# A change to a kernel

A Trainium2 kernel in Tile for eight cores. Each change is traced through the code before it is run; then its result is given, and at the end why.

## The inputs

From the reference program:

~~~python
D_MODEL = 2048
BATCH = 1
SEQ = 512
DEPTH = 1
GRID_W = 64
CTX_LEN = 256
D_MIX = D_MODEL
D_S5 = D_MIX // 2
D_CONV = D_MIX - D_S5
S5_GROUP = 16
S5_GROUPS = D_S5 // S5_GROUP
S5_STATE = 64
N_DIR = 2
CONV_WIDTH = 3
D_IN = 2 * D_S5 + 4 * D_CONV
DEEPNORM_ALPHA = (2.0 * DEPTH) ** 0.25
DEEPNORM_BETA = (8.0 * DEPTH) ** -0.25
LN_EPS = 1e-6
DT_MIN = 1e-3
DT_MAX = 1e-1
kernel_name = 'hybrid_s5_shortconv_deepnorm_dit'
_drawn_inputs = setup_float32
def setup_float32(seed: int = 0) -> dict:
    key = jax.random.key(0)
    ks = jax.random.split(key, 24)
    f32 = jnp.float32
    def nrm(k, shape, s):
        return s * jax.random.normal(k, shape, f32)
    s5_a = (DEPTH, N_DIR, S5_GROUPS, S5_STATE)
    s5_b = (DEPTH, N_DIR, S5_GROUPS, S5_STATE, S5_GROUP)
    s5_c = (DEPTH, N_DIR, S5_GROUPS, S5_GROUP, S5_STATE)
    n_idx = jnp.arange(S5_STATE, dtype=f32)
    return {
        'x': nrm(ks[0], (BATCH, SEQ, D_MODEL), 1.0),
        'c': nrm(ks[1], (BATCH, D_MODEL), 1.0),
        'ctx': nrm(ks[2], (BATCH, CTX_LEN, D_MODEL), 1.0),
        'c_ctx': nrm(ks[3], (D_MODEL,), 1.0),
        'w_ada': nrm(ks[4], (DEPTH, D_MODEL, 3 * D_MODEL), 0.5 * D_MODEL ** -0.5),
        'b_ada': nrm(ks[5], (DEPTH, 3 * D_MODEL), 0.02),
        'w_in': nrm(ks[6], (DEPTH, D_MODEL, D_IN), D_MODEL ** -0.5),
        's5_a_re': -0.5 + nrm(ks[7], s5_a, 0.01),
        's5_a_im': math.pi * n_idx + nrm(ks[8], s5_a, 0.01),
        's5_log_dt': jax.random.uniform(ks[9], (DEPTH, N_DIR, S5_GROUPS), f32,
                                        math.log(DT_MIN), math.log(DT_MAX)),
        's5_b_re': nrm(ks[10], s5_b, (2 * S5_GROUP) ** -0.5),
        's5_b_im': nrm(ks[11], s5_b, (2 * S5_GROUP) ** -0.5),
        's5_c_re': nrm(ks[12], s5_c, S5_STATE ** -0.5),
        's5_c_im': nrm(ks[13], s5_c, S5_STATE ** -0.5),
        's5_d': nrm(ks[14], (DEPTH, D_S5), 1.0),
        'w_glu': nrm(ks[15], (DEPTH, D_S5, D_S5), D_S5 ** -0.5),
        'b_glu': nrm(ks[16], (DEPTH, D_S5), 0.02),
        'conv_w': nrm(ks[17], (DEPTH, CONV_WIDTH, D_CONV), CONV_WIDTH ** -0.5),
        'conv_b': nrm(ks[18], (DEPTH, D_CONV), 0.02),
        'w_out': nrm(ks[19], (DEPTH, D_MIX, D_MODEL), DEEPNORM_BETA * D_MIX ** -0.5),
        'ln_g': 1.0 + nrm(ks[20], (DEPTH, D_MODEL), 0.02),
        'ln_b': nrm(ks[21], (DEPTH, D_MODEL), 0.02),
    }
def setup_float32(seed=0):
    import zlib
    import numpy as np
    out = dict(_drawn_inputs(seed))
    spreads = {}
    factors = {'ctx': 64.0,
     'c_ctx': 64.0,
     'b_ada': 6.986,
     's5_a_re': 64.0,
     's5_a_im': 64.0,
     's5_log_dt': 64.0,
     's5_b_re': 64.0,
     's5_b_im': 64.0,
     's5_c_re': 64.0,
     's5_c_im': 64.0,
     'w_glu': 6.407,
     'b_glu': 64.0,
     'conv_b': 32.255,
     'ln_g': 8.265,
     'ln_b': 7.949}
    for name, (base, spread) in spreads.items():
        noise = np.random.default_rng([zlib.crc32(name.encode()), seed]).standard_normal(out[name].shape)
        drawn = base * np.exp(spread * noise) if base else spread * noise
        out[name] = __import__('jax').numpy.asarray(drawn.astype(out[name].dtype))
    for name, factor in factors.items():
        out[name] = (out[name] * factor).astype(out[name].dtype)
    return out
def setup_inputs():
    return {k: jnp.asarray(v).astype(jnp.bfloat16) for k, v in setup_float32(0).items()}
~~~

## The kernel

This version passes the check below.

~~~python
import math
from concourse import mybir
import concourse.bass as bass
from concourse.masks import make_identity
from concourse.libnrt import (
    PhysicalAddress,
    get_dma_mask_from_physical,
    logical_to_physical_core_id,
)
from concourse.kernels.custom_comms.operand import DstId, remote_transfer
BF = mybir.dt.bfloat16
F32 = mybir.dt.float32
ALU = mybir.AluOpType
AF = mybir.ActivationFunctionType
AX = mybir.AxisListType
GROUPS = [list(range(8))]
ALPHA = 2.0 ** 0.25
EPS = 1e-6
MAGIC = 12582912.0
TWO_PI = 6.2831850
SH8 = ("core_a", "core_b", "hbm")
def input_shard_spec():
    return {
        "ctx": (None, SH8, None),
        "s5_a_re": (None, None, SH8, None),
        "s5_a_im": (None, None, SH8, None),
        "s5_log_dt": (None, None, SH8),
        "s5_b_re": (None, None, SH8, None, None),
        "s5_b_im": (None, None, SH8, None, None),
        "s5_c_re": (None, None, SH8, None, None),
        "s5_c_im": (None, None, SH8, None, None),
        "s5_d": (None, SH8),
        "w_glu": (None, None, SH8),
        "b_glu": (None, SH8),
        "conv_w": (None, None, SH8),
        "conv_b": (None, SH8),
        "w_out": (None, None, SH8),
        "ln_g": (None, SH8),
        "ln_b": (None, SH8),
    }
def kernel(tc, ins, outs):
    nc = tc.nc
    with (
        nc.allow_low_precision(reason="bf16 activations"),
        nc.allow_non_contiguous_dma(reason="parameter layouts"),
        tc.sbuf_pool(name="sb", bufs=1) as sb,
        tc.psum_pool(name="pm", bufs=2) as pm,
        tc.psum_pool(name="pb", bufs=1) as pb,
    ):
        _body(tc, nc, ins, outs[0], sb, pm, pb)
def _sync_dep(tc, later, earlier, why):
    tc.add_manual_dep(
        later.ins,
        earlier.ins.name,
        mybir.DependencyInfo(mybir.DependencyClass.Sync, mybir.DependencyReason.DATA),
        reason=why,
    )
def _body(tc, nc, ins, out, sb, pm, pb):
    def st(shape, dt, name, tag=None):
        return sb.tile(shape, dt, name=name, tag=tag or name)
    xg = [st([128, 8, 4, 96], BF, f"xg{i}") for i in range(4)]
    mall = st([128, 8, 4, 2], F32, "mall")
    Gall = st([128, 8, 512], BF, "Gall")
    Ocv = [st([128, 8, 256], BF, f"Ocv{i}") for i in range(2)]
    Os5 = [st([128, 8, 256], BF, f"Os5{i}") for i in range(2)]
    vall = [st([128, 8, 6], F32, f"vall{i}") for i in range(4)]
    shared = [t[:] for t in (*xg, mall, Gall, *Ocv, *Os5, *vall)]
    E = mybir.EngineType
    with (
        tc.collective(replica_groups=GROUPS, shared_outs=shared, sems=20) as cc,
        tc.manual_schedule(engines={E.PE, E.Activation, E.DVE, E.Pool, E.SP}),
    ):
        _inner(tc, nc, ins, out, sb, pm, pb, st, cc, xg, mall, Gall, Ocv, Os5, vall)
def _inner(tc, nc, ins, out, sb, pm, pb, st, cc, xg, mall, Gall, Ocv, Os5, vall):
    V, S, G, T = nc.vector, nc.scalar, nc.gpsimd, nc.tensor
    free = list(cc.sems)
    oall = [t[:].rearrange("p r k n -> p (r k n)")[:, 0:2048].rearrange("p (r c) -> p r c", r=8) for t in xg]
    HALVES = (slice(0, 8), slice(8, 16))
    NP = 9
    def bank(tag, shape, dt, name):
        return pb.tile(shape, dt, name=name, tag=tag)
    def tt(eng, out_, a, b, op):
        return eng.tensor_tensor(out_, a, b, op)
    def allgather(dst, src, pattern):
        recv = free.pop(0)
        inc = cc.remote_dma_broadcast_einops(dst, src, remote_sem=recv, repeat=pattern)
        trig = cc.triggers[-1]
        cc.wait_inc(recv, inc, acquire=[dst])
        return trig
    def send_to_first(parts):
        slots = [free.pop(0) for _ in parts]
        for arm in tc.SwitchCoreId([mybir.EngineType.Pool], n=256):
            first = arm.logical - arm.logical % 8
            def phys(r):
                return logical_to_physical_core_id(first + r, arm.node_id_4, trn_type="TRN2")
            me, rank, dst = arm.pa.phys, arm.logical % 8, phys(0)
            pa = PhysicalAddress.from_phys(dst)
            arrivals = sum(bin(get_dma_mask_from_physical(phys(r), dst)).count("1") for r in range(1, 8))
            for (n, pr), slot in zip(parts, slots):
                if rank != 0:
                    cc.remote_dma_fused([
                        remote_transfer(
                            dst_ids=[DstId(rid=pa.rid, pnc=pa.pnc)],
                            dma_engine_mask=get_dma_mask_from_physical(me, dst),
                            remote_sem=slot.sem, src=oall[n][pr, 0, :], dst=oall[n][pr, rank, :],
                        )
                    ])
                else:
                    cc.wait_inc(slot, arrivals, acquire=[oall[n][pr]])
    xs = st([96, 2048], BF, "xs")
    prow = st([22, 128], BF, "prow")
    ldt = st([8, 2], BF, "ldt")
    rows = st([32, 128], BF, "rows")
    barow = st([4, 128], BF, "barow")
    btr = st([16, 2, 64, 16], BF, "btr")
    cn = st([128, 2, 2, 64], BF, "cn")
    dcol = st([128, 1], BF, "dcol")
    wg = st([128, 8, 128], BF, "wg")
    wa = [st([128, 16, 256], BF, f"wa{s}") for s in range(2)]
    wu = st([128, 16, 128], BF, "w_u")
    wav = ins["w_ada"][0].rearrange("(k p) (s r c) -> p s k r c", p=128, s=3, r=8)
    w_in = ins["w_in"][0].rearrange("(k p) (s r c) -> p s k r c", p=128, s=6, r=8)
    bav = ins["b_ada"][0].rearrange("(s r b p) -> s r b p", s=3, r=8, b=2)
    xr = ins["x"][0].rearrange("(r t) d -> r t d", r=8)
    pid = nc.sync.partition_id()
    nc.scalar.dma_start(out=xs[0:32, :], in_=ins["ctx"][0])
    nc.scalar.dma_start(out=prow[0:8, :], in_=ins["s5_a_re"][0].rearrange("d (a b) p -> (d a) (b p)", b=2))
    nc.scalar.dma_start(out=prow[8:16, :], in_=ins["s5_a_im"][0].rearrange("d (a b) p -> (d a) (b p)", b=2))
    nc.scalar.dma_start(out=rows[0:16, :], in_=ins["c"][0].rearrange("(k p) -> k p", p=128))
    nc.scalar.dma_start(out=rows[16:32, :], in_=ins["c_ctx"][:].rearrange("(k p) -> k p", p=128))
    G.dma_start(out=ldt[:], in_=ins["s5_log_dt"][0].rearrange("d (a b) -> (d a) b", b=2))
    def slab_part(t, s, ks):
        return nc.sync.dma_start(
            out=t[:, ks, :], in_=w_in[:, s, ks, bass.ds(pid, 1), :].rearrange("p k r c -> p k (r c)")
        )
    def ada_part(s, dst, ks):
        return nc.sync.dma_start(
            out=dst[:, ks, :], in_=wav[:, s, ks, bass.ds(pid, 1), :].rearrange("p k r c -> p k (r c)")
        )
    slabs = {"zs": st([128, 16, 128], BF, "w_zs")}
    QUARTERS = [slice(4 * i, 4 * i + 4) for i in range(4)]
    nc.sync.dma_start(out=xs[32:96, :], in_=xr[bass.ds(pid, 1), :, :].rearrange("r t d -> (r t) d"))
    for ks in HALVES:
        ada_part(0, wa[0], ks)
    for s in range(2):
        nc.sync.dma_start(out=barow[2 * s : 2 * s + 2, :], in_=bav[s, bass.ds(pid, 1)].rearrange("r b p -> (r b) p"))
    for ks in HALVES:
        ada_part(1, wa[1], ks)
    slab_part(wu, 0, QUARTERS[0])
    for ri, nm in enumerate(("s5_c_re", "s5_c_im")):
        nc.sync.dma_start(out=cn[:, :, ri, :], in_=ins[nm][0].rearrange("d g h p -> (g h) d p"))
    for ri, nm in enumerate(("s5_b_re", "s5_b_im")):
        nc.sync.dma_start(out=btr[8 * ri : 8 * ri + 8], in_=ins[nm][0].rearrange("d (a b) p h -> (d a) b p h", b=2))
    warm = st([1, 1], F32, "warm")
    ident = st([128, 128], BF, "ident")
    make_identity(nc, ident[:])
    ramp = st([128, 96], F32, "ramp")
    G.iota(ramp[:], pattern=[[1, 96]], base=0, channel_multiplier=0,
           allow_small_or_imprecise_dtypes=True)
    mhalf = st([128, 4], F32, "mhalf")
    G.memset(mhalf[:], -0.5)
    qpi = st([128, 1], F32, "qpi")
    G.memset(qpi[:], 1.5707962)
    epsc = st([128, 1], F32, "epsc")
    G.memset(epsc[:], EPS)
    S.activation(warm[:], mhalf[0:1, 0:1], AF.Exp)
    pidx = st([128, 1], mybir.dt.int32, "pidx")
    G.iota(pidx[:], pattern=[[0, 1]], base=0, channel_multiplier=1)
    G.dma_start(out=dcol[:], in_=ins["s5_d"][0].rearrange("(p o) -> p o", o=1))
    G.dma_start(out=prow[16:19, :], in_=ins["conv_w"][0])
    G.dma_start(out=prow[19:20, :], in_=ins["conv_b"][:])
    G.dma_start(out=prow[20:21, :], in_=ins["b_glu"][:])
    R = st([128, 2, 8, 16, 16], BF, "R")
    Rv = [R[:, ri].rearrange("p (i d a) m h -> p d i a (m h)", i=2, d=2) for ri in range(2)]
    for ri in range(2):
        G.memset(Rv[ri][:, 0, :, :, 128:256], 0.0)
        G.memset(Rv[ri][:, 1, :, :, 0:128], 0.0)
    def uord(ap):
        return ap.rearrange("p (d i a) -> p i d a", d=2, i=2)
    def uview(ap):
        return ap.rearrange("p (i d a) -> p i d a", d=2, i=2)
    ldx = st([8, 2, 64], BF, "ldx")
    scol = st([128, 24], F32, "scol")
    are, aim = scol[:, 0:8], scol[:, 8:16]
    dt_ = st([128, 8], F32, "dt")
    zr = st([128, 8], F32, "zr")
    tau = st([128, 8], F32, "tau")
    rnd = st([128, 8], F32, "rnd")
    tau8 = st([128, 8], F32, "tau8")
    xa = st([128, 2, 8, NP + 1], F32, "xa")
    ya = st([128, 2, 8, NP + 1], F32, "ya")
    ek = st([128, 8, NP], F32, "ek")
    th = st([128, 8], F32, "th")
    sa = st([128, 2, 8, NP + 1], F32, "sa")
    def frac(x, r):
        V.tensor_scalar(r, x, MAGIC, None, ALU.add)
        V.tensor_scalar(r, r, MAGIC, None, ALU.subtract)
        tt(V, x, x, r, ALU.subtract)
    def negfrac(y, x):
        V.tensor_scalar(y, x, MAGIC, None, ALU.add)
        return V.scalar_tensor_tensor(y, y, MAGIC, x, ALU.subtract, ALU.subtract)
    perm = st([96, 96], BF, "perm")
    V.tensor_copy(perm[:, 0:32], ident[0:96, 31::-1])
    V.tensor_copy(perm[:, 32:96], ident[0:96, 95:31:-1])
    hmask = st([128, 16], F32, "hmask")
    V.tensor_reduce(hmask[:], ident[:].rearrange("p (g h) -> p h g", h=16), AX.X, ALU.add)
    V.tensor_scalar(pidx[:], pidx[:], 16, 4, ALU.bitwise_and, ALU.logical_shift_right)
    gmask = st([128, 2], F32, "gmask")
    V.tensor_copy(gmask[:, 1:2], pidx[:])
    V.tensor_scalar(gmask[:, 0:1], gmask[:, 1:2], -1.0, 1.0, ALU.mult, ALU.add)
    V.tensor_copy(ldx[:], ldt[:].unsqueeze(2).to_broadcast([8, 2, 64]))
    pps = bank("b0", [128, 24], BF, "pps")
    T.transpose(pps[:, 16:24], ldx[:].rearrange("a b p -> a (b p)"), ident[0:8, 0:8])
    T.transpose(pps[:, 0:16], prow[0:16, :], ident[0:16, 0:16])
    tps = bank("b2", [128, 32], BF, "tps")
    T.transpose(tps[:], rows[:], ident[0:32, 0:32])
    bst = st([96, 4, 6], F32, "bst")
    bap = bank("b1", [128, 4], BF, "bap")
    T.transpose(bap[:], barow[:], ident[0:4, 0:4])
    def row_stats(i):
        V.bn_stats(bst[:, i, :], xs[:, 512 * i : 512 * (i + 1)])
    cT = st([128, 32], F32, "cT")
    cth = st([128, 32], F32, "cth")
    sT = st([128, 16, 2], BF, "sT")
    for q in range(4):
        row_stats(q)
    mv = st([96, 2], F32, "mv")
    V.bn_aggr(mv[:], bst[:].rearrange("p a s -> p (a s)"))
    rstd = st([96, 1], F32, "rstd")
    V.tensor_scalar(rstd[:], mv[:, 1:2], EPS, None, ALU.add)
    tt(G, rstd[:], rstd[:], mhalf[0:96, 0:1], ALU.pow)
    V.tensor_copy(cT[:], tps[:])
    S.activation(cth[:], cT[:], AF.Tanh, scale=0.5)
    for x in (2, 0, 1):
        V.tensor_copy(uview(scol[:, 8 * x : 8 * x + 8]), uord(pps[:, 8 * x : 8 * x + 8]))
        if x == 2:
            S.activation(dt_[:], scol[:, 16:24], AF.Exp)
    xn = st([96, 2048], BF, "xn")
    nbias = st([96, 1], F32, "nbias")
    V.scalar_tensor_tensor(nbias[:], mv[:, 0:1], -1.0, rstd[:], ALU.mult, ALU.mult)
    V.tensor_scalar(xn[:, 0:1024], xs[:, 0:1024], mv[:, 0:1], rstd[:], ALU.subtract, ALU.mult)
    S.activation(xn[:, 1024:2048], xs[:, 1024:2048], AF.Identity, scale=rstd[:], bias=nbias[:])
    V.scalar_tensor_tensor(cth[:], cth[:], 1.0, cT[:], ALU.add, ALU.mult)
    V.tensor_scalar(sT[:].rearrange("p k w -> p w k"), cth[:].rearrange("p (w k) -> p w k", w=2), 0.5, None, ALU.mult)
    tt(V, zr[:], are, dt_[:], ALU.mult)
    tt(V, ek[:], zr[:].unsqueeze(2).to_broadcast([128, 8, NP]),
       ramp[:, 0:NP].unsqueeze(1).to_broadcast([128, 8, NP]), ALU.mult)
    S.activation(ek[:], ek[:], AF.Exp)
    S.activation(th[:], zr[:], AF.Tanh, scale=0.5)
    V.scalar_tensor_tensor(tau[:], aim, 1.0 / (2.0 * math.pi), dt_[:], ALU.mult, ALU.mult)
    bacol = st([128, 4], F32, "bacol")
    V.tensor_copy(bacol[:], bap[:])
    V.tensor_scalar(bacol[:, 2:4], bacol[:, 2:4], 1.0, None, ALU.add)
    S.activation(warm[:], mhalf[0:1, 0:1], AF.Sin)
    xT = st([128, 16, 96], BF, "xT")
    xtp = [bank(f"b{4 + half}", [128, 8, 96], BF, f"xtp{half}") for half in range(2)]
    mps = [bank(f"b{(3, 2)[b]}", [128, 2, 2], F32, f"mps{b}") for b in range(2)]
    def mods(s, ks):
        for b in range(2):
            for k in range(ks.start, ks.stop):
                T.matmul(mps[b][:, s, :], wa[s][:, k, 128 * b : 128 * b + 128], sT[:, k, :],
                         start=(k == 0), stop=(k == 15))
    for k in range(16):
        if k == 8:
            mods(0, slice(0, 16))
        T.transpose(xtp[k // 8][:, k % 8, :], xn[:, 128 * k : 128 * k + 128], ident[0:96, 0:96])
    V.tensor_copy(xT[:, 0:8, :], xtp[0][:])
    frac(tau[:], rnd[:])
    V.tensor_scalar(tau8[:], tau[:], 8.0, None, ALU.mult)
    frac(tau8[:], rnd[:])
    S.copy(xT[:, 8:16, :], xtp[1][:])
    def share_tokens(i):
        return allgather(xg[i][:].rearrange("p r k n -> p r (k n)"),
                         xT[:, 4 * i : 4 * i + 4, :].rearrange("p k n -> p (k n)"), "R p c -> S p R c")
    trig = [share_tokens(0)]
    xr2 = st([128, 8, 96], F32, "xr2")
    yr = st([128, 8, 96], F32, "yr")
    tt(G, xr2[:], tau8[:].unsqueeze(2).to_broadcast([128, 8, 96]),
       ramp[:].unsqueeze(1).to_broadcast([128, 8, 96]), ALU.mult)
    G.tensor_scalar(yr[:], xr2[:], MAGIC, None, ALU.add)
    for ks in HALVES:
        mods(1, ks)
    tt(V, xa[:, 0, :, 0:NP], tau[:].unsqueeze(2).to_broadcast([128, 8, NP]),
       ramp[:, 0:NP].unsqueeze(1).to_broadcast([128, 8, NP]), ALU.mult)
    V.tensor_scalar(xa[:, 0, :, NP], tau[:], 0.5, None, ALU.mult)
    V.tensor_scalar(xa[:, 1], xa[:, 0], 0.25, None, ALU.add)
    mloc = st([128, 4, 2], F32, "mloc")
    for b in range(2):
        tt(V, mloc[:].rearrange("p (s b) w -> p b s w", b=2)[:, b], mps[b][:],
           bacol[:].rearrange("p (s b) -> p b s", b=2)[:, b].unsqueeze(2).to_broadcast([128, 2, 2]), ALU.add)
    angles_done = negfrac(ya[:], xa[:])
    _sync_dep(tc, slab_part(wu, 0, QUARTERS[1]), angles_done, "leave room for the exchanges")
    S.activation(sa[:], ya[:], AF.Sin, scale=-TWO_PI)
    cz = st([128, 2, 2, 128], BF, "cz")
    cps = bank("b0", [128, 2, 2, 128], BF, "cps")
    cpad = st([128, 2, 2, 4, 2, 16], BF, "cpad")
    cpf = cpad[:].rearrange("p d r a b h -> p d r (a b h)")
    rot = st([128, 2, 8, 96], BF, "rot")
    dec = st([128, 8, 96], F32, "dec")
    allgather(mall[:], mloc[:], "R p b w -> S p R b w")
    trig.append(share_tokens(1))
    P = st([128, 2, 8, NP], F32, "P")
    tt(V, P[:, 0], ek[:], sa[:, 1, :, 0:NP], ALU.mult)
    powers_done = tt(V, P[:, 1], ek[:], sa[:, 0, :, 0:NP], ALU.mult)
    for q in (2, 3):
        _sync_dep(tc, slab_part(wu, 0, QUARTERS[q]), powers_done, "leave room for the exchanges")
    PW = st([128, 2, 2, 8, 8], BF, "PW")
    Pv = P[:].rearrange("p r (i d a) k -> p d (r i) a k", i=2, d=2)
    PX = [st([128, 16, 8, 16], BF, f"PX{i}") for i in range(2)]
    def order_powers(wv, lo, hi):
        o = PW[:, wv].rearrange("p r (i d a) k -> p d (r i) a k", i=2, d=2)
        V.tensor_copy(o[:, 0], Pv[:, 0, :, :, lo])
        V.tensor_copy(o[:, 1], Pv[:, 1, :, :, hi])
    def widen_powers(wv):
        G.tensor_copy(PX[wv][:].rearrange("p u k h -> p (u k) h"),
                      PW[:, wv].rearrange("p r u k -> p (r u k)").unsqueeze(2).to_broadcast([128, 128, 16]))
    V.tensor_scalar(hmask[:], hmask[:], dcol[:], None, ALU.mult)
    order_powers(0, slice(7, None, -1), slice(0, 8))
    order_powers(1, slice(1, 9), slice(8, 0, -1))
    s2 = sa[:, 0, :, NP]
    xi_ = P[:, 1, :, 1]
    x1, x2, x3, xr_, q1, q2, q3, q4, y1, y2, den = (st([128, 8], F32, f"fx{i}")[:] for i in range(11))
    F = st([128, 2, 8], F32, "F")
    chain = [
        lambda: V.scalar_tensor_tensor(x1, s2, 2.0, s2, ALU.mult, ALU.mult),
        lambda: V.scalar_tensor_tensor(x2, ek[:, :, 1], 1.0, th[:], ALU.add, ALU.mult),
        lambda: tt(V, y1, are, are, ALU.mult),
        lambda: tt(V, y2, aim, aim, ALU.mult),
        lambda: V.tensor_scalar(x3, x1, -1.0, 1.0, ALU.mult, ALU.add),
        lambda: tt(V, q2, xi_, aim, ALU.mult),
        lambda: tt(V, y1, y1, y2, ALU.add),
        lambda: tt(V, x3, x3, x2, ALU.mult),
        lambda: tt(V, q4, xi_, are, ALU.mult),
        lambda: V.reciprocal(den, y1),
        lambda: tt(V, xr_, x3, x1, ALU.subtract),
        lambda: tt(V, q1, xr_, are, ALU.mult),
        lambda: tt(V, q3, xr_, aim, ALU.mult),
        lambda: tt(V, q1, q1, q2, ALU.add),
        lambda: tt(V, q3, q4, q3, ALU.subtract),
        lambda: tt(V, F[:, 0], q1, den, ALU.mult),
        lambda: tt(V, F[:, 1], q3, den, ALU.mult),
    ]
    c3 = st([128, 3, 8, 16], BF, "c3")
    c3v = c3[:].rearrange("p r (i d a) h -> p r d i a h", i=2, d=2)
    cpv = cpad[:].rearrange("p d r (i a) b h -> p d r i a b h", i=2)
    SPLIT = [("VVVS", "SGSV")] * 3 + [("VVVV", "SGSG")]
    def modulate(i):
        for k in range(4 * i, 4 * i + 4):
            r_, kk, m = k // 2, k % 2, k % 4
            for w, (ts, eng) in enumerate(((slice(32, 96), SPLIT[i][0][m]), (slice(0, 32), SPLIT[i][1][m]))):
                ap, sc, sh = xg[i][:, :, m, ts], mall[:, r_, 2 + kk, w : w + 1], mall[:, r_, kk, w : w + 1]
                if eng == "S":
                    S.activation(ap, ap, AF.Identity, scale=sc, bias=sh)
                else:
                    (V if eng == "V" else G).tensor_scalar(ap, ap, sc, sh, ALU.mult, ALU.add)
    ups = [bank(f"b{4 + i}", [128, 4, 12, 8], F32, f"ups{i}") for i in range(2)]
    def u_proj(i):
        for k in range(4 * i, 4 * i + 4):
            for q in range(2):
                T.matmul(ups[q][:].rearrange("p r j t -> p r (j t)"), wu[:, k, :],
                         xg[i][:, 4 * q : 4 * q + 4, k % 4, :], start=(k == 0), stop=(k == 15))
    btp = bank("b1", [128, 16, 16], BF, "btp")
    btf = btr[:].rearrange("r b p h -> r (b p) h")
    for h in range(16):
        T.transpose(btp[:, h, :], btf[:, :, h], ident[0:16, 0:16])
    for b in range(2):
        S.activation(cz[:, :, :, 64 * b : 64 * b + 64], cn[:], AF.Copy, scale=gmask[:, b : b + 1])
    for d in range(2):
        for ri in range(2):
            T.transpose(cps[:, d, ri, :], cz[:, d, ri, :], ident[:])
    S.copy(dec[:], ek[:, :, 8:9].to_broadcast([128, 8, 96]))
    for step in chain[:7]:
        step()
    modulate(0)
    trig.append(share_tokens(2))
    widen_powers(0)
    S.copy(cpf[:, :, 0, :], cps[:, :, 0, :])
    S.activation(cpf[:, :, 1, :], cps[:, :, 1, :], AF.Copy, scale=-1.0)
    bt = st([128, 2, 8, 16], F32, "bt")
    bto = bt[:].rearrange("p r (i d a) h -> p r d i a h", i=2, d=2)
    bti = btp[:].rearrange("p h (r d i a) -> p r d i a h", r=2, d=2, i=2)
    for ri in range(2):
        for d in range(2):
            S.copy(bto[:, ri, d], bti[:, ri, d])
    for step in chain[7:]:
        step()
    u_proj(0)
    modulate(1)
    widen_powers(1)
    trig.append(share_tokens(3))
    u_proj(1)
    V.scalar_tensor_tensor(yr[:], yr[:], MAGIC, xr2[:], ALU.subtract, ALU.subtract)
    Bb = st([128, 3, 8, 16], BF, "Bb")
    t1 = st([128, 2, 8, 16], F32, "t1", "pc")
    t2 = st([128, 2, 8, 16], F32, "t2", "ps")
    tt(V, t1[:], F[:].unsqueeze(3).to_broadcast([128, 2, 8, 16]), bt[:], ALU.mult)
    tt(V, t2[:, 0], F[:, 0].unsqueeze(2).to_broadcast([128, 8, 16]), bt[:, 1], ALU.mult)
    tt(V, t2[:, 1], F[:, 1].unsqueeze(2).to_broadcast([128, 8, 16]), bt[:, 0], ALU.mult)
    inflight = [trig[-2]] * 3
    def paced(d):
        _sync_dep(tc, d, inflight[-3], "leave room for the exchanges")
        inflight.append(d)
    def load_slab(nm, s):
        slabs[nm] = st([128, 16, 128], BF, "w_" + nm, {"bg": "xn", "zc": "xs"}.get(nm))
        for ks in HALVES:
            paced(slab_part(slabs[nm], s, ks))
    for ks in (QUARTERS[0], slice(4, 16)):
        paced(slab_part(slabs["zs"], 1, ks))
    load_slab("v", 2)
    load_slab("cg", 4)
    load_slab("zc", 5)
    load_slab("bg", 3)
    paced(nc.sync.dma_start(out=wg[:], in_=ins["w_glu"][0].rearrange("(k p) n -> p k n", p=128)))
    wgate = st([128, 16, 256], BF, "wgate", "wa0")
    bgate = st([128, 2], BF, "bgate")
    wov = ins["w_out"][0].rearrange("(k p) n -> p k n", p=128)
    xres = st([128, 4, 256], BF, "xres")
    paced(nc.sync.dma_start(
        out=xres[:],
        in_=ins["x"][0].rearrange("(n p) (r c) -> p n r c", p=128, r=8)[:, :, bass.ds(pid, 1), :].rearrange("p n r c -> p n (r c)"),
    ))
    for ks in HALVES:
        paced(ada_part(2, wgate, ks))
    paced(nc.sync.dma_start(out=bgate[:], in_=bav[2, bass.ds(pid, 1)].rearrange("r b p -> p (r b)")))
    lng = st([128, 256], BF, "lng")
    lnb = st([128, 256], BF, "lnb")
    wo = st([128, 16, 256], BF, "wo", "R")
    S.activation(rot[:, 0], yr[:], AF.Sin, scale=-TWO_PI)
    modulate(2)
    S.activation(xr2[:], yr[:], AF.Abs)
    def widen(t3, j):
        return t3[:, j : j + 2].rearrange("p r u h -> p (r u) h").unsqueeze(2).to_broadcast([128, 16, 8, 16])
    w1 = st([128, 2, 8, 128], BF, "w1")
    w2 = st([128, 2, 8, 128], BF, "w2")
    def w4(t):
        return t[:].rearrange("p r u (k h) -> p (r u) k h", h=16)
    v1 = st([128, 2, 8, 128], BF, "v1")
    def v_half(j):
        tt(G, v1[:, j].rearrange("p u (k h) -> p u k h", h=16), PX[1][:, 8 * j : 8 * j + 8],
           c3[:, j].unsqueeze(2).to_broadcast([128, 8, 8, 16]), ALU.mult)
    for j in range(3):
        for d in range(2):
            tt(G, c3v[:, j, d], cpv[:, d, j % 2, :, :, 0], cpv[:, d, j % 2, :, :, 1], ALU.add)
    tt(V, Bb[:, 0], t1[:, 0], t1[:, 1], ALU.subtract)
    tt(V, Bb[:, 1], t2[:, 0], t2[:, 1], ALU.add)
    V.tensor_copy(Bb[:, 2], Bb[:, 0])
    tt(V, w4(w1), PX[0][:], widen(Bb, 0), ALU.mult)
    modulate(3)
    S.activation(rot[:, 1], xr2[:], AF.Sin, scale=-TWO_PI, bias=qpi[:])
    tt(V, w4(w2), PX[0][:], widen(Bb, 1), ALU.mult)
    for ri, (w_, op) in enumerate(((w1, ALU.subtract), (w2, ALU.add))):
        wv = [w_[:, j].rearrange("p (i d a) n -> p d i a n", i=2, d=2) for j in range(2)]
        tt(V, Rv[ri][:, 0, :, :, 0:128], wv[0][:, 0], wv[1][:, 0], op)
        tt(V, Rv[ri][:, 1, :, :, 128:256], wv[0][:, 1], wv[1][:, 1], op)
    WT = st([128, 2, 8, 128], BF, "WT")
    K4 = bank("b0", [128, 240], F32, "K4")
    kb = st([128, 15, 16], BF, "kb")
    VP = st([128, 2, 8, 128], BF, "VP", "PX0")
    v2 = st([128, 2, 8, 128], BF, "v2")
    for j in range(2):
        v_half(j)
    tt(G, VP[:, 0], v1[:, 0], v1[:, 1], ALU.add)
    tt(G, w4(v2), PX[1][:], widen(c3, 1), ALU.mult)
    tt(G, VP[:, 1], v2[:, 0], v2[:, 1], ALU.subtract)
    def w_tables():
        for ri in range(2):
            wtp = bank(f"b{2 + ri}", [128, 8, 128], BF, f"wtp{ri}")
            for u in range(8):
                base = 8 * ((u // 2) % 2)
                T.transpose(wtp[:, u, :], R[:, ri, u, base : base + 8, :].rearrange("p m h -> p (m h)"), ident[:])
            (V.tensor_copy if ri == 0 else S.copy)(WT[:, ri], wtp[:])
    M = st([128, 8, 8, 16], BF, "M")
    def m_kernels():
        for gp in range(4):
            first = True
            for d in range(2):
                u = (gp // 2) * 4 + d * 2 + gp % 2
                for ri in range(2):
                    T.matmul(
                        K4[32 * gp : 32 * gp + 32, :],
                        cpad[:, d, ri, gp].rearrange("p b h -> p (b h)"),
                        R[:, ri, u].rearrange("p m h -> p (m h)")[:, 16 * d : 16 * d + 240],
                        start=first, stop=(d == 1 and ri == 1),
                        tile_position=(0, 32 * gp),
                    )
                    first = False
        S.copy(kb[:].rearrange("p m h -> p (m h)"), K4[:])
        tt(V, kb[:, 7, :], K4[:, 112:128], hmask[:], ALU.add)
    mtp = bank("b1", [128, 8, 128], BF, "mtp")
    def m_transposes():
        for t_ in range(8):
            T.transpose(mtp[:, t_, :], kb[:, 7 - t_ : 15 - t_, :].rearrange("p m h -> p (m h)"), ident[:])
    def m_tables():
        S.copy(M[:].rearrange("p g t h -> p t g h"), mtp[:].rearrange("p t (g h) -> p t g h", h=16))
    class Projection:
        def __init__(self, name):
            self.w, self.k = slabs[name], 0
            self.ps = pm.tile([128, 512], F32, name=name + "ps", tag="mm")
        def run(self, n):
            for k in range(self.k, self.k + n):
                T.matmul(self.ps[:].rearrange("p (r n) -> p r n", r=8), self.w[:, k, :],
                         xg[k // 4][:, :, k % 4, 32:96], start=(k == 0), stop=(k == 15))
            self.k += n
            return self.ps
    def gate_parts(ps, name):
        t_ = st([128, 512], BF, name + "_t")
        S.activation(t_[:], ps[:], AF.Tanh, scale=0.5)
        z_ = st([128, 512], BF, name + "_z", "gate_z")
        S.copy(z_[:], ps[:])
        return t_, z_
    def gate_join(t_, z_, name):
        V.scalar_tensor_tensor(t_[:], t_[:], 1.0, z_[:], ALU.add, ALU.mult)
        return t_
    zsp = Projection("zs")
    u_proj(2)
    pp3 = bank("b0", [128, 22], BF, "pp3")
    T.transpose(pp3[:], prow[:], ident[0:22, 0:22])
    pcol = st([128, 5], F32, "pcol")
    u_proj(3)
    V.memset(dec[:, :, 0:1], 0.0)
    ut = st([128, 96, 8], BF, "ut")
    for q in range(2):
        S.copy(ut[:, 32 + 32 * q : 64 + 32 * q, :].rearrange("p (r j) t -> p r j t", r=4), ups[q][:, :, 4:12, :])
        S.copy(ut[:, 16 * q : 16 * q + 16, :].rearrange("p (r j) t -> p r j t", r=4), ups[q][:, :, 0:4, :])
    S.activation(warm[:], mhalf[0:1, 0:1], AF.Gelu_apprx_tanh)
    zsp.run(4)
    us = st([96, 8, 8, 16], BF, "us")
    usp = [bank(f"b{4 + q}", [96, 4, 128], BF, f"usp{q}") for q in range(2)]
    for q in range(2):
        for t_ in range(4):
            T.transpose(usp[q][:, t_, :], ut[:, :, 4 * q + t_], ident[:])
        eng = V.tensor_copy if q == 0 else S.copy
        eng(us[:, :, 4 * q : 4 * q + 4, :].rearrange("j g t h -> j t g h"),
            usp[q][:].rearrange("j t (g h) -> j t g h", h=16))
    w_tables()
    V.tensor_copy(pcol[:], pp3[:, 16:21])
    hbglu = st([128, 1], F32, "hbglu")
    V.tensor_scalar(hbglu[:], pcol[:, 4:5], 0.5, None, ALU.mult)
    zsp.run(4)
    uc = st([128, 2, 2, 4, 96], BF, "uc")
    for i in range(2):
        for d in range(2):
            utp = bank(f"b{4 - 2 * i + d}", [128, 4, 96], BF, f"utp{i}{d}")
            for g in range(4):
                T.transpose(utp[:, g, :], us[:, 4 * i + g].rearrange("j t h -> j (t h)"),
                            ident[0:96, 0:96] if d == 0 else perm[:])
            (V.tensor_copy if d == 0 else S.copy)(uc[:, i, d], utp[:])
    Gy = st([64, 2, 8, 4, 16], BF, "Gy")
    Gc = st([128, 64, 8], BF, "Gc")
    Gcf = Gc[:].rearrange("p j t -> p (j t)")
    wins, full = slice(31, 95), slice(0, 96)
    wsb = [st([128, 2, 2, 2, 96], BF, f"wsb{i}") for i in range(2)]
    hs = [st([128, 2, 4, 64], BF, f"hs{i}") for i in range(2)]
    def chunk_inputs(i):
        for d in range(2):
            wps = bank(f"b{4 - 2 * i + d}", [128, 2, 2, 96], F32, f"wps{i}{d}")
            for ri in range(2):
                for a in range(2):
                    for b in range(2):
                        T.matmul(
                            wps[64 * b : 64 * b + 64, ri, a, :],
                            WT[:, ri, 4 * i + 2 * d + a, 64 * b : 64 * b + 64],
                            uc[:, i, d, 2 * a + b, :],
                            start=True, stop=True,
                        )
            (V.tensor_copy if (i, d) == (0, 0) else S.copy)(wsb[i][:, :, d], wps[:])
    def states(i):
        us_ = slice(4 * i, 4 * i + 4)
        wf = wsb[i][:].rearrange("p r d a j -> p r (d a) j")
        def rb(ri, w):
            return rot[:, ri, us_, w].unsqueeze(1).to_broadcast([128, 2, 4, w.stop - w.start])
        qc = st([128, 2, 4, 96], BF, f"qc{i}", "qc")
        qs = st([128, 2, 4, 96], BF, f"qs{i}", "qs")
        tt(V, qc[:], wf, rb(1, full), ALU.mult)
        tt(V, qs[:], wf, rb(0, full), ALU.mult)
        gi = st([128, 2, 4, 96], BF, f"gi{i}", "gi")
        tt(V, gi[:, 0], qc[:, 0], qs[:, 1], ALU.add)
        tt(V, gi[:, 1], qc[:, 1], qs[:, 0], ALU.subtract)
        go = st([128, 2, 4, 96], BF, f"go{i}")
        for ri in range(2):
            V.tensor_tensor_scan(
                go[:, ri].rearrange("p a j -> p (a j)"),
                dec[:, us_].rearrange("p a j -> p (a j)"),
                gi[:, ri].rearrange("p a j -> p (a j)"),
                0.0, ALU.mult, ALU.add,
            )
        pc = st([128, 2, 4, 64], BF, f"pc{i}", "pc")
        ps_ = st([128, 2, 4, 64], BF, f"ps{i}", "ps")
        tt(V, pc[:], go[:, :, :, wins], rb(1, wins), ALU.mult)
        tt(V, ps_[:], go[:, :, :, wins], rb(0, wins), ALU.mult)
        for d in range(2):
            u2 = slice(2 * d, 2 * d + 2)
            jj = slice(None) if d == 0 else slice(None, None, -1)
            tt(V, hs[i][:, 0, u2, jj], pc[:, 0, u2], ps_[:, 1, u2], ALU.subtract)
            tt(V, hs[i][:, 1, u2, jj], ps_[:, 0, u2], pc[:, 1, u2], ALU.add)
    def outputs(i):
        yps = [bank(f"b{4 + b}", [64, 2, 128], F32, f"yps{i}{b}") for b in range(2)]
        for a in range(2):
            for b in range(2):
                g = 2 * a + b
                T.matmul(yps[b][:, a, :], uc[:, i, 0, g, 32:96], M[:, 4 * i + g].rearrange("p t h -> p (t h)"),
                         start=(a == 0), stop=False, skip_group_check=True)
        for a in range(2):
            for d in range(2):
                for ri in range(2):
                    for b in range(2):
                        pb_ = slice(64 * b, 64 * b + 64)
                        T.matmul(yps[b][:, a, :], hs[i][pb_, ri, 2 * d + a, :], VP[pb_, ri, 4 * i + 2 * d + a, :],
                                 start=False, stop=(d == 1 and ri == 1), skip_group_check=True)
        for b in range(2):
            S.activation(
                Gy[:, i].rearrange("j t (a b) h -> j b a t h", b=2)[:, b],
                yps[b][:].rearrange("j a (t h) -> j a t h", h=16),
                AF.Gelu_apprx_tanh,
            )
    def gather_g(i):
        gtp = bank("b0", [128, 8, 64], BF, f"gtp{i}")
        pr = slice(64 * i, 64 * i + 64)
        for t_ in range(8):
            T.transpose(gtp[pr, t_, :], Gy[:, i, t_].rearrange("j g h -> j (g h)"), ident[0:64, 0:64])
        S.copy(Gc[pr].rearrange("p j t -> p t j"), gtp[pr])
        allgather(Gall[pr], Gcf[pr], "R p n -> S p R n")
    m_kernels()
    zsp.run(3)
    chunk_inputs(0)
    m_transposes()
    chunk_inputs(1)
    zsp.run(5)
    m_tables()
    states(0)
    zs_t, zs_z = gate_parts(zsp.ps, "zs")
    vpj = Projection("v")
    vpj.run(16)
    vsb = st([128, 512], F32, "vsb", "btr")
    S.copy(vsb[:], vpj.ps[:])
    cgp = Projection("cg")
    cgp.run(4)
    outputs(0)
    cgp.run(6)
    gather_g(0)
    inflight += [cc.triggers[-1]] * 3
    for ks in HALVES:
        paced(nc.sync.dma_start(out=wo[:, ks], in_=wov[:, ks]))
    cgp.run(2)
    states(1)
    zs2 = gate_join(zs_t, zs_z, "zs")
    outputs(1)
    cgp.run(4)
    sv = st([128, 512], F32, "sv")
    tt(V, sv[:], cgp.ps[:], vsb[:], ALU.mult)
    gps = bank("b1", [128, 2], F32, "gps")
    gsum = st([128, 2], F32, "gsum")
    gcol = st([128, 2], BF, "gcol")
    gtps = bank("b4", [128, 2, 128], F32, "gtps")
    gbc = st([128, 256], BF, "gbc")
    wog = st([128, 16, 256], BF, "wog", "wa1")
    def gate_columns():
        for b in range(2):
            for k in range(16):
                T.matmul(gps[:, b : b + 1], wgate[:, k, 128 * b : 128 * b + 128], sT[:, k, 0:1],
                         start=(k == 0), stop=(k == 15))
        tt(V, gsum[:], gps[:], bgate[:], ALU.add)
        V.tensor_scalar(gcol[:], gsum[:], 1.0 / ALPHA, None, ALU.mult)
    def gate_rows():
        for b in range(2):
            T.matmul(gtps[:, b, :], gcol[:, b : b + 1].to_broadcast([128, 128]), ident[:], start=True, stop=True)
        S.copy(gbc[:], gtps[:].rearrange("p b n -> p (b n)"))
    def fold_gate(ks):
        tt(V, wog[:, ks], wo[:, ks], gbc[:].unsqueeze(1).to_broadcast([128, 8, 256]), ALU.mult)
    gate_columns()
    gather_g(1)
    inflight += [cc.triggers[-1]] * 3
    paced(nc.sync.dma_start(out=lng[:], in_=ins["ln_g"][0].partition_broadcast(128)))
    paced(nc.sync.dma_start(out=lnb[:], in_=ins["ln_b"][0].partition_broadcast(128)))
    cvt = st([128, 512], F32, "cvt", "xT")
    V.tensor_scalar(cvt[:], sv[:], pcol[:, 1:2], pcol[:, 3:4], ALU.mult, ALU.add)
    s3 = sv[:].rearrange("p (r c) -> p r c", c=64)
    cv3 = cvt[:].rearrange("p (r c) -> p r c", c=64)
    V.scalar_tensor_tensor(cv3[:, :, 1:64], s3[:, :, 0:63], pcol[:, 0:1], cv3[:, :, 1:64], ALU.mult, ALU.add)
    V.scalar_tensor_tensor(cv3[:, :, 0:63], s3[:, :, 1:64], pcol[:, 2:3], cv3[:, :, 0:63], ALU.mult, ALU.add)
    zpj = Projection("zc")
    zpj.run(2)
    gate_rows()
    zpj.run(14)
    gz = st([128, 512], BF, "gz")
    V.scalar_tensor_tensor(gz[:], zs2[:], 0.25, Gcf, ALU.mult, ALU.mult)
    fold_gate(HALVES[0])
    zc2 = gate_join(*gate_parts(zpj.ps, "zc"), "zc")
    cb = st([128, 512], F32, "cb", "btr")
    V.scalar_tensor_tensor(cb[:], cvt[:], 0.5, zc2[:], ALU.mult, ALU.mult)
    sg = st([128, 512], BF, "sg")
    os5 = st([128, 512], BF, "os5")
    ocv = st([128, 512], BF, "ocv")
    def conv_gate(hf):
        ts = slice(256 * hf, 256 * hf + 256)
        ps = pm.tile([128, 256], F32, name=f"bgps{hf}", tag="mm")
        for k in range(16):
            T.matmul(ps[:].rearrange("p (r n) -> p r n", r=4), slabs["bg"][:, k, :],
                     xg[k // 4][:, 4 * hf : 4 * hf + 4, k % 4, 32:96], start=(k == 0), stop=(k == 15))
        tt(V, ocv[:, ts], ps[:], cb[:, ts], ALU.mult)
        allgather(Ocv[hf][:], ocv[:, ts], "R p n -> S p R n")
    def glu(hf):
        ts = slice(256 * hf, 256 * hf + 256)
        glp = bank(f"b{2 + hf}", [128, 256], F32, f"glp{hf}")
        for r in range(8):
            T.matmul(glp[:], wg[:, r, :], Gall[:, r, ts], start=(r == 0), stop=(r == 7))
        S.activation(sg[:, ts], glp[:], AF.Tanh, scale=0.5, bias=hbglu[:])
        V.scalar_tensor_tensor(os5[:, ts], sg[:, ts], 1.0, gz[:, ts], ALU.add, ALU.mult)
        allgather(Os5[hf][:], os5[:, ts], "R p n -> S p R n")
    conv_gate(0)
    glu(0)
    fold_gate(HALVES[1])
    glu(1)
    S.activation(warm[:], epsc[0:1, :], AF.Sqrt)
    lnga = st([128, 256], F32, "lnga")
    S.mul(lnga[:], lng[:], ALPHA)
    conv_gate(1)
    ops = [bank(f"b{i}", [128, 256], F32, f"ops{i}") for i in (1, 5, 2, 3)]
    vst = st([128, 4, 6], F32, "vst")
    def project_out(n, src, k0, last):
        for r in range(8):
            T.matmul(ops[n][:], src[n // 2][:, r, 128 * (n % 2) : 128 * (n % 2) + 128],
                     wog[:, k0 + r, :], start=False, stop=last and r == 7)
    for n in range(4):
        T.matmul(ops[n][:], ident[:], xres[:, n], start=True, stop=False)
    for n in range(4):
        project_out(n, Os5, 0, False)
        project_out(n, Ocv, 8, True)
    mv2 = st([128, 4, 2], F32, "mv2")
    rs2 = st([128, 4], F32, "rs2")
    vv = st([128, 4, 256], F32, "vv", "w1")
    def stats(n):
        V.bn_stats(vst[:, n, :], ops[n][:])
        allgather(vall[n][:], vst[:, n, :], "R p s -> S p R s")
    def scale_of(n):
        V.bn_aggr(mv2[:, n, :], vall[n][:].rearrange("p r s -> p (r s)"))
        S.activation(rs2[:, n : n + 1], mv2[:, n, 1:2], AF.Sqrt, scale=ALPHA * ALPHA, bias=epsc[:])
    def center(n):
        V.scalar_tensor_tensor(vv[:, n], ops[n][:], mv2[:, n, 0:1], lnga[:], ALU.subtract, ALU.mult)
    def finish(n):
        V.reciprocal(rs2[:, n : n + 1], rs2[:, n : n + 1])
        V.scalar_tensor_tensor(oall[n][:, 0, :], vv[:, n], rs2[:, n : n + 1], lnb[:], ALU.mult, ALU.add)
    whole = slice(0, 128)
    parts = [[(0, whole)], [(1, whole)], [(2, whole)], [(3, slice(0, 64)), (3, slice(64, 128))]]
    stats(0)
    for n in range(4):
        scale_of(n)
        if n == 2:
            stats(3)
        center(n)
        if n < 2:
            stats(n + 1)
        finish(n)
        send_to_first(parts[n])
    with tc.If(pid == 0):
        for n, pr in sum(parts, []):
            nc.sync.dma_start(
                out=out[0, 128 * n + pr.start : 128 * n + pr.stop, :].rearrange("t (r c) -> t r c", r=8),
                in_=oall[n][pr],
            )
~~~

## The check

Each version is built for the chip and then run in the instruction-level simulator with its race detector on. The run must end, and the outputs must be finite and agree with the reference within bounds. A version can fail by a data race, a semaphore race, a deadlock, NaN or inf, wrong values, a read of memory that it has not written, or a refusal by the build. The simulator fills memory that was never written with NaN and refuses most reads of bytes that still belong to an earlier tile. Tile gives a tile its slot at its first write; tiles of one tag take their slots in the order in which the code first writes them, while other ready work may be reordered; a deadlock over slots is found when the kernel is built.

## Change 1, to the kernel above

~~~diff
--- before.py
+++ after.py
@@ -681,13 +681,9 @@
     zpj = Projection("zc")
     zpj.run(2)
     gate_rows()
-    zpj.run(14)
     gz = st([128, 512], BF, "gz")
     V.scalar_tensor_tensor(gz[:], zs2[:], 0.25, Gcf, ALU.mult, ALU.mult)
     fold_gate(HALVES[0])
-    zc2 = gate_join(*gate_parts(zpj.ps, "zc"), "zc")
-    cb = st([128, 512], F32, "cb", "btr")
-    V.scalar_tensor_tensor(cb[:], cvt[:], 0.5, zc2[:], ALU.mult, ALU.mult)
     sg = st([128, 512], BF, "sg")
     os5 = st([128, 512], BF, "os5")
     ocv = st([128, 512], BF, "ocv")
@@ -705,27 +701,31 @@
         for r in range(8):
             T.matmul(glp[:], wg[:, r, :], Gall[:, r, ts], start=(r == 0), stop=(r == 7))
         S.activation(sg[:, ts], glp[:], AF.Tanh, scale=0.5, bias=hbglu[:])
+    def gate_s5(hf):
+        ts = slice(256 * hf, 256 * hf + 256)
         V.scalar_tensor_tensor(os5[:, ts], sg[:, ts], 1.0, gz[:, ts], ALU.add, ALU.mult)
         allgather(Os5[hf][:], os5[:, ts], "R p n -> S p R n")
+    zpj.run(10)
+    glu(0)
+    gate_s5(0)
+    zpj.run(4)
+    fold_gate(HALVES[1])
+    zc2 = gate_join(*gate_parts(zpj.ps, "zc"), "zc")
+    cb = st([128, 512], F32, "cb", "btr")
+    V.scalar_tensor_tensor(cb[:], cvt[:], 0.5, zc2[:], ALU.mult, ALU.mult)
     conv_gate(0)
-    glu(0)
-    fold_gate(HALVES[1])
-    glu(1)
-    S.activation(warm[:], epsc[0:1, :], AF.Sqrt)
     lnga = st([128, 256], F32, "lnga")
     S.mul(lnga[:], lng[:], ALPHA)
     conv_gate(1)
     ops = [bank(f"b{i}", [128, 256], F32, f"ops{i}") for i in (1, 5, 2, 3)]
     vst = st([128, 4, 6], F32, "vst")
-    def project_out(n, src, k0, last):
-        for r in range(8):
-            T.matmul(ops[n][:], src[n // 2][:, r, 128 * (n % 2) : 128 * (n % 2) + 128],
-                     wog[:, k0 + r, :], start=False, stop=last and r == 7)
-    for n in range(4):
+    def project_out(n, order):
         T.matmul(ops[n][:], ident[:], xres[:, n], start=True, stop=False)
-    for n in range(4):
-        project_out(n, Os5, 0, False)
-        project_out(n, Ocv, 8, True)
+        for j, (src, k0) in enumerate(order):
+            for r in range(8):
+                T.matmul(ops[n][:], src[n // 2][:, r, 128 * (n % 2) : 128 * (n % 2) + 128],
+                         wog[:, k0 + r, :], start=False, stop=(j == 1 and r == 7))
+    s5_cv, cv_s5 = ((Os5, 0), (Ocv, 8)), ((Ocv, 8), (Os5, 0))
     mv2 = st([128, 4, 2], F32, "mv2")
     rs2 = st([128, 4], F32, "rs2")
     vv = st([128, 4, 256], F32, "vv", "w1")
@@ -734,24 +734,47 @@
         allgather(vall[n][:], vst[:, n, :], "R p s -> S p R s")
     def scale_of(n):
         V.bn_aggr(mv2[:, n, :], vall[n][:].rearrange("p r s -> p (r s)"))
-        S.activation(rs2[:, n : n + 1], mv2[:, n, 1:2], AF.Sqrt, scale=ALPHA * ALPHA, bias=epsc[:])
+        rs = rs2[:, n : n + 1]
+        if n == 0:
+            V.tensor_scalar(rs, mv2[:, n, 1:2], ALPHA * ALPHA, EPS, ALU.mult, ALU.add)
+            tt(G, rs, rs, mhalf[:, 0:1], ALU.pow)
+        else:
+            S.activation(rs, mv2[:, n, 1:2], AF.Sqrt, scale=ALPHA * ALPHA, bias=epsc[:])
     def center(n):
         V.scalar_tensor_tensor(vv[:, n], ops[n][:], mv2[:, n, 0:1], lnga[:], ALU.subtract, ALU.mult)
     def finish(n):
-        V.reciprocal(rs2[:, n : n + 1], rs2[:, n : n + 1])
+        if n > 0:
+            V.reciprocal(rs2[:, n : n + 1], rs2[:, n : n + 1])
         V.scalar_tensor_tensor(oall[n][:, 0, :], vv[:, n], rs2[:, n : n + 1], lnb[:], ALU.mult, ALU.add)
     whole = slice(0, 128)
     parts = [[(0, whole)], [(1, whole)], [(2, whole)], [(3, slice(0, 64)), (3, slice(64, 128))]]
+    project_out(0, s5_cv)
+    glu(1)
+    S.activation(warm[:], epsc[0:1, :], AF.Sqrt)
+    project_out(1, s5_cv)
+    project_out(2, cv_s5)
+    project_out(3, cv_s5)
     stats(0)
-    for n in range(4):
-        scale_of(n)
-        if n == 2:
-            stats(3)
-        center(n)
-        if n < 2:
-            stats(n + 1)
-        finish(n)
-        send_to_first(parts[n])
+    gate_s5(1)
+    scale_of(0)
+    center(0)
+    finish(0)
+    stats(1)
+    send_to_first(parts[0])
+    scale_of(1)
+    center(1)
+    finish(1)
+    stats(2)
+    send_to_first(parts[1])
+    scale_of(2)
+    center(2)
+    stats(3)
+    finish(2)
+    send_to_first(parts[2])
+    scale_of(3)
+    center(3)
+    finish(3)
+    send_to_first(parts[3])
     with tc.If(pid == 0):
         for n, pr in sum(parts, []):
             nc.sync.dma_start(
~~~

### Trace

1. The diff, hunk by hunk.
 - `zpj.run(14)` becomes `zpj.run(10)` and `zpj.run(4)` around `glu(0)` and `gate_s5(0)`. It touches pm tag "mm", banks b2 and b3, and slabs["zc"].
 - `zc2`, `cb` (tag "btr") and `fold_gate(HALVES[1])` move after `gate_s5(0)`.
 - `glu` loses its DVE product and its allgather, which become `gate_s5(hf)`. That touches os5, Os5[hf] and one receive semaphore.
 - `project_out(n, order)` now contains the opening identity matmul and takes an order of sources. It touches ops[n] in b1, b5, b2, b3.
 - `scale_of(0)` uses a DVE affine and a Pool `pow` instead of Sqrt; `finish(0)` drops the reciprocal.
 - The tail is unrolled. `glu(1)` comes after `project_out(0, ...)`, and `gate_s5(1)` comes after `stats(0)`.

2. The zc projection. Do the split runs still cover k = 0..15 once? `zpj.run(2)` gives 0..1, `run(10)` gives 2..11 and `run(4)` gives 12..15. `start=(k == 0)` and `stop=(k == 15)` each occur once. The interposed `glu(0)` writes glp0 in b2, while zpj holds a slot of pm, so its bank's bits are not cleared. `gate_parts(zpj.ps, ...)` comes after the last run. This closes.

3. Names and moved writes.
 - `gate_s5(0)` reads sg[:, 0:256], written by `S.activation(sg[:, ts], ...)` in `glu(0)`, and gz, written earlier.
 - `cb` reads `cvt` and `zc2`, both written before it. It is written before `conv_gate(0)` reads `cb[:, ts]`.
 - `cb` shares tag "btr" with vsb, whose last reader is the `sv` product, well before.
 - wog[:, 8:16] is written by `fold_gate(HALVES[1])` before `conv_gate(0)`, hence before any `project_out`.

4. PSUM banks. ops are b1, b5, b2, b3 for n = 0..3.
 - `project_out(0)` takes b1, whose gps was last read by `gsum` long before.
 - `glu(1)` then writes glp1 in b3. The ops[3] handle for b3 is created earlier, but its first write is in `project_out(3, cv_s5)`, after glp1 is written. A slot goes by first write, so glp1 has b3 first and ops[3] follows the tanh that reads glp1.
 - ops[2] in b2 follows glp0, read by the tanh of `glu(0)`.
 - In each bank the identity matmul has `start=True`, and the sixteen others have `start=False`. The last has `stop=(j == 1 and r == 7)`.
 
 No other group opens in the same bank in between.

5. `scale_of(0)`. `rs` is [128, 1] float32 in SBUF. DVE computes var·ALPHA² + EPS, and Pool raises it to mhalf = -0.5. GpSimd cannot touch PSUM by the Trainium skill's PSUM page, but rs and mhalf are both in SBUF. The result is already the reciprocal root, so skipping `V.reciprocal` for n = 0 is consistent. This closes by `if n > 0:`.

6. The gathered Os5. Which lines write Os5[1], and which read it first?
 - The writer is `allgather(Os5[hf][:], os5[:, ts], ...)` in `gate_s5(1)`, through remote writes from all the cores, closed by `cc.wait_inc(recv, inc, acquire=[dst])`.
 - The reader is `src[n // 2][:, r, ...]` in `project_out`. Trips: n = 0 and n = 1 use index 0, so Os5[0], delivered by `gate_s5(0)`. n = 2 and n = 3 use index 1, so Os5[1].
 - With `cv_s5 = ((Ocv, 8), (Os5, 0))`, n = 2 first runs r = 0..7 on Ocv[1], then at j = 1 runs r = 0..7 on Os5[1]. The same holds for n = 3.

 The tail's order is `project_out(0)`, `glu(1)`, the Sqrt warm-up, `project_out(1)`, `project_out(2, cv_s5)`, `project_out(3, cv_s5)`, `stats(0)`, `gate_s5(1)`.

 So all sixteen reads of Os5[1] are written before its only allgather. Does another line fill Os5[1]? Its mentions are its `st(...)`, the `shared` list, the arguments of `_inner`, `gate_s5` and the orders `s5_cv` and `cv_s5` that `project_out` takes. `glu(1)` now stops at `sg`, so it sends nothing.

7. Could a dependency still hold the matmuls back? Waits are derived from earlier accessors in the code. For these reads there is no earlier `cc.wait_inc` with `acquire=` of Os5[1], so there is no receive wait to attach. PE is under `tc.manual_schedule`, so its order is as written. Ocv[1] does impose a wait, on `conv_gate(1)`'s receive semaphore, but that is a different gather.

 Could the data arrive in time anyway? The local share of Os5[1] needs DVE's product, which is queued after `V.bn_stats(vst[:, 0, :], ops[0][:])`. The Pool trigger also stands behind `stats(0)`'s allgather and its `wait_inc`. That wait needs vst from the other cores. PE meanwhile needs only `glu(1)`, `project_out(1)` and eight matmuls on Ocv[1]. The DMA page of the Trainium skill gives about 2 µs of fixed cost per DMA, and two gathers in series precede the arrival. The read comes well before it.

8. What do the reads return? Os5 is a plain tile with its own tag and has never been written, so its bytes are the NaN fill. The matmul reads unwritten memory, and its result would make ops[2] and ops[3] NaN. If some peer's write landed during the reads, it would also be a race, since no printed line orders the two. The unwritten read is met earlier.

9. The remaining places. Does `send_to_first(parts[0])` overwrite core 0's xg[0] while it is still read? A peer sends after `scale_of(0)`, which needs core 0's vst[0]. That needs `project_out(0)`, which on PE follows `conv_gate(1)`, the last reader of xg. MATMULs complete in program order by the TensorE page, so this closes. Receive semaphores: 4 for tokens, 1 for mall, 2 for Gall, 2 for Ocv, 2 for Os5, 4 for vall and 5 for parts make 20, equal to `sems=20`. No wait depends on PE in a cycle, because the matmuls on Os5[1] do not wait, so no deadlock appears.

10. Weighing. One fault stands: `project_out(2, cv_s5)` and `project_out(3, cv_s5)` read Os5[1] before `gate_s5(1)` fills it, certain by the order of the code. The forecast is a read of never-written memory. A race with the peers' writes to Os5[1] ranks second, and NaN downstream third.

Verdict before the run: it reads memory that it has not written, or goes out of bounds (chance of passing: 3 in 100).

### Result

The version read memory that it had not written, or went out of bounds.

~~~text
concourse.bass_interp.WorkerFailure: Worker process crashed during simulation: 1 (exit code 1), 3 (exit code 1), 4 (exit code 1), 5 (exit code 1), 6 (exit code 1)
Worker 1 raised RuntimeError: Attempt to read data for sbuf tensor Os51_112 (id: 15) accessed memory that's uninitialized
(The other workers' errors are in this exception's `raised`, and on stderr.)
~~~

## Trying a fix

Steps 6 and 8 found this fault. `Os51_112` in worker 1's error is the tile named `Os51`, `Os5[1]`, read by `project_out(2, cv_s5)` or `project_out(3, cv_s5)`. Both must follow `gate_s5(1)` in the code, so that its receive count orders their reads.

~~~diff
--- before.py
+++ after.py
@@ -753,8 +753,8 @@
     S.activation(warm[:], epsc[0:1, :], AF.Sqrt)
     project_out(1, s5_cv)
+    stats(0)
+    gate_s5(1)
     project_out(2, cv_s5)
     project_out(3, cv_s5)
-    stats(0)
-    gate_s5(1)
     scale_of(0)
     center(0)
~~~

The reads of `Os5[1]` now come after its `acquire=`, while the Ocv-first order, the split GLU and the early `stats(0)` stay. Each engine keeps its own order. PE gains a wait for the gather, whose product needs `glu(1)` and whose trigger stands behind `stats(0)`; neither needs `ops[2]` or `ops[3]`, so no cycle forms. Semaphores stay at 20. A fault that the crash hid in the unrolled tail remains the main risk. Chance of passing: 89 in 100.

The patched version passed the check.

The run confirms that the order of the code was the fault and that the patch cures it; the patched version was not run on a chip. No stage of the change is given up: PE, DVE and Pool keep their written orders, and the matmuls on `Os5[1]` now wait for its gather. `gate_s5(1)` alone, moved above `project_out(2, cv_s5)`, is another place to mend; `stats(0)` need not move.

## Why change 1 failed

`cc.wait_inc(recv, inc, acquire=[dst])` makes this core's later accesses of `dst` wait; an access written earlier carries no wait for the gather. Before the change, `glu(1)` itself ended in the allgather and stood ahead of every `project_out`, which protected these reads.

On a chip the matmuls could likewise start without the data and sum whatever the tile holds into ops[2] and ops[3] (not run). The code settles that nothing makes them wait for the gather.

The trace in hindsight. Step 6 decided it, by setting the reads of Os5[1] against the place of its one gather.

Step 7 is false in "The Pool trigger also stands behind `stats(0)`'s allgather and its `wait_inc`": the `wait_inc` executes nothing and holds no engine, so "two gathers in series precede the arrival" fails too. The send is queued behind the earlier trigger, not behind its arrival. Also false there is "needs only `glu(1)`, `project_out(1)` and eight matmuls": the identity matmul of n = 2 comes first as well. "The read comes well before it" was a timing guess; the missing wait suffices.

Step 1 also lists bank b3 for the split of `zpj.run(14)`; `glu(0)`, which stands between the two runs, writes only b2. The recount of 20 semaphores holds. The race ranked second is gone in the patched version, whose reads wait. The message settles, for worker 1, that the unwritten read is met first.

To carry over. When a gather is split out of a function and reordered, check that every read that needs the gathered data still comes after the call in the code, because `acquire=` binds later accesses, not earlier ones.
